# A change to a kernel

A Trainium2 kernel in Tile. Each change is traced through the code before it is run; then its result is given, and at the end why.

## The inputs

From the reference program:

~~~python
D_MODEL = 1024
BATCH = 1
SEQ = 1024
DEPTH = 1
DEC_BATCH = 8
DEC_SEQ = 1
PAST_LEN = 8192
PAGE_SIZE = 128
D_MIX = 2 * D_MODEL
HGRN_HEADS = 8
HGRN_DK = 128
HGRN_DV = 128
D_HGRN = HGRN_HEADS * HGRN_DV
HGRN_CHUNK = 64
SSM_HEADS = 16
SSM_HEAD_DIM = 64
D_SSM = SSM_HEADS * SSM_HEAD_DIM
SSM_STATE = 128
SSM_GROUPS = 2
SSM_CONV = 4
SSM_CHUNK = 128
CONV_DIM = D_SSM + 2 * SSM_GROUPS * SSM_STATE
DT_MIN = 0.001
DT_MAX = 0.1
D_FF = 2816
FFN_CONV = 3
EPS = 1e-6
IN_SIZES = (HGRN_HEADS * HGRN_DK, HGRN_HEADS * HGRN_DK, D_HGRN, D_HGRN, D_SSM, CONV_DIM, SSM_HEADS)
D_IN = sum(IN_SIZES)
kernel_name = 'hymba_hgrn2_mamba2_convffn_step'
~~~

The reference program's inputs, by name, type and shape:

~~~text
x_prompt: float32 [1, 1024, 1024]
x_sample: float32 [8, 1, 1024]
state_hgrn: float32 [1, 8, 8, 128, 128]
state_ssm: float32 [1, 8, 16, 64, 128]
state_conv_ssm: float32 [1, 8, 3, 1536]
state_conv_ffn: float32 [1, 8, 2, 2816]
norm1_w: float32 [1, 1024]
w_in: float32 [1, 1024, 6672]
hgrn_lb: float32 [2, 1024]
hgrn_norm_w: float32 [1, 128]
ssm_conv_w: float32 [1, 4, 1536]
ssm_conv_b: float32 [1, 1536]
ssm_dt_bias: float32 [1, 16]
ssm_a_log: float32 [1, 16]
ssm_d: float32 [1, 16]
ssm_norm_w: float32 [1, 1024]
w_out: float32 [1, 2048, 1024]
norm2_w: float32 [1, 1024]
w_up: float32 [1, 1024, 5632]
ffn_conv_w: float32 [1, 3, 2816]
ffn_conv_b: float32 [1, 2816]
w_down: float32 [1, 2816, 1024]
final_norm_w: float32 [1024]
~~~

## The kernel

This version passes the check below. Parts that the changes do not touch are left out, as marked.

~~~python
from contextlib import ExitStack
import concourse.bass as bass
import concourse.tile as tile
from concourse import mybir
from concourse._compat import with_exitstack
from concourse.masks import make_identity
F32 = mybir.dt.float32
F32R = mybir.dt.float32r
U8 = mybir.dt.uint8
AF = mybir.ActivationFunctionType
ALU = mybir.AluOpType
PSUM = bass.MemoryType.PSUM
DRAM = bass.MemoryType.DRAM
P = 128
DM = 1024
T = 1024
ND = 8
NT = T + ND
CH = 344
NCH = 3
KT = DM // P
H = 8
SH = 16
CHUNK = 128
NC = T // CHUNK
DFF = 2816
FT = DFF // P
# ... lines 28 to 35 stand in the diff
def hybrid_layer(
    ctx: ExitStack, tc: tile.TileContext,
    x_prompt, x_sample, state_hgrn, state_ssm, state_conv_ssm, state_conv_ffn,
    norm1_w, w_in, hgrn_lb, hgrn_norm_w, ssm_conv_w, ssm_conv_b, ssm_dt_bias,
    ssm_a_log, ssm_d, ssm_norm_w, w_out, norm2_w, w_up, ffn_conv_w, ffn_conv_b,
    w_down, final_norm_w,
    y_prompt, y_sample, hgrn_prompt, hgrn_sample, ssm_prompt, ssm_sample,
    cs_prompt, cs_sample, cf_prompt, cf_sample,
):
    nc = tc.nc
    V, A, G, PE, SP = nc.vector, nc.scalar, nc.gpsimd, nc.tensor, nc.sync
    const = ctx.enter_context(tc.tile_pool(name="const", bufs=1))
    wpool = ctx.enter_context(tc.tile_pool(name="wpool", bufs=2))
    small = ctx.enter_context(tc.tile_pool(name="small", bufs=2))
    psmm = ctx.enter_context(tc.tile_pool(name="psmm", bufs=3, space=PSUM))
    psmx = ctx.enter_context(tc.tile_pool(name="psmx", bufs=5, space=PSUM))
    dram = ctx.enter_context(tc.tile_pool(name="dscr", bufs=1, space=DRAM))
    cnt = [0]
# ... lines 54 to 76 stand in the diff
    xtm = []
    def load_x(i):
        n = P if i < 8 else ND
        xt = tl("big", "xt")[:, :DM]
        SP.dma_start(xt[:n], x_prompt[0, i * P:(i + 1) * P, :] if i < 8 else x_sample[:, 0, :])
        xtm.append((xt, i * P, n))
    def first_norm(tiles):
        xs = []
        for i in tiles:
            xt, t0, n = xtm[i]
            xn = [half("xn"), half("xn")]
            ss = small.tile([P, 4], F32, tag="ss", bufs=4, name=nm("ss"))
            for i in range(2):
                A.activation(xn[i][:n], xt[:n, i * 512:(i + 1) * 512], AF.Square, accum_out=ss[:n, i:i + 1])
            V.tensor_tensor(ss[:n, 2:3], ss[:n, 0:1], ss[:n, 1:2], op=ALU.add)
            A.activation(ss[:n, 3:4], ss[:n, 2:3], AF.Sqrt, bias=epsc[:n], scale=1.0 / DM)
            V.reciprocal(ss[:n, 3:4], ss[:n, 3:4])
            for i in range(2):
                V.tensor_scalar(xn[i][:n], xt[:n, i * 512:(i + 1) * 512], ss[:n, 3:4], None, op0=ALU.mult)
            xs.append((xn, t0, n))
        c0, c1 = xs[0][1], xs[-1][1] + xs[-1][2]
        for k in range(KT):
            tp = bank("tp")
            for xn, t0, n in xs:
                PE.transpose(tp[:, t0 - c0:t0 - c0 + n], xn[k // 4][:n, (k % 4) * P:(k % 4 + 1) * P], ident[:n, :n])
            A.activation(hT_hi[k][:, c0:c1], tp[:, :c1 - c0], AF.Copy, scale=col("n1", k))
            V.scalar_tensor_tensor(hT_lo[k][:, c0:c1], tp[:, :c1 - c0], col("n1", k),
                                   hT_hi[k][:, c0:c1].bitcast(F32), op0=ALU.mult, op1=ALU.subtract)
# ... lines 105 to 111 stand in the diff
                w += n
            A.copy(xT[:, i0 * P:i0 * P + w], tp[:, :w])
        SP.dma_start(xT_d[k], xT[:, :NT])
    ident = const.tile([P, P], F32, name="ident")
    make_identity(nc, ident)
    ones = const.tile([P, P], F32, name="ones")
    G.memset(ones, 1.0)
    tri = const.tile([P, P], F32, name="tri")
    G.affine_select(tri, ones, pattern=[[1, P]], compare_op=ALU.is_ge, fill=0.0, base=0, channel_multiplier=-1)
    epsc = const.tile([P, 1], F32, name="epsc")
    G.memset(epsc, EPS)
    def block_lower(dst, src, b):
        G.affine_select(
            dst.rearrange("p (c t) -> p c t", t=b), src.rearrange("p (c t) -> p c t", t=b),
            pattern=[[b, P // b], [0, b]], compare_op=ALU.is_gt, fill=0.0, base=0, channel_multiplier=-1)
    mge8 = const.tile([P, P], F32, name="mge8")
    block_lower(mge8, ones, 8)
    lowf = tl("e", "lowf")[:, :4 * P].rearrange("p (a t) -> p a t", t=P)
    block_lower(lowf[:, 1, :], ones, 1)
    block_lower(lowf[:, 2, :], ones, 2)
    block_lower(lowf[:, 3, :], ones, 4)
    mlev = const.tile([P, 3, P], U8, name="mlev")
    for i in range(3):
        nxt = lowf[:, i + 2, :] if i < 2 else mge8
        V.tensor_tensor(mlev[:, i, :], lowf[:, i + 1, :], nxt, op=ALU.subtract)
    vrows = tl("e", "vrows")[:, :2 * P].rearrange("p (a t) -> p a t", t=P)
    G.memset(vrows, 0.0)
# ... lines 139 to 145 stand in the diff
        load_x(i)
    r = vec("n1", norm1_w[0].rearrange("(a b) -> a b", b=P), 0, 0)
    r = vec("lb", hgrn_lb.rearrange("r (a b) -> (r a) b", b=P), 0, r)
    r = vec("cw", ssm_conv_w[0].rearrange("r (a b) -> (r a) b", b=P), 0, r)
    r = vec("cb", ssm_conv_b[0].rearrange("(a b) -> a b", b=P), 0, r)
    r = vec("hn", hgrn_norm_w, 0, r)
    r = vec("sn", ssm_norm_w[0].rearrange("(a b) -> a b", b=P), 0, r)
    r = vec("n2", norm2_w[0].rearrange("(a b) -> a b", b=P), 0, r)
    r = vec("fw", ffn_conv_w[0].rearrange("r (a b) -> (r a) b", b=P), 1, 0)
    r = vec("fb", ffn_conv_b[0].rearrange("(a b) -> a b", b=P), 1, r)
    vps = bank("vps")
    for i in range(2):
        PE.transpose(vps[:, i * P:(i + 1) * P], vrows[:, i, :], ident)
    vcol = const.tile([P, 2 * P], F32, name="vcol")
    V.tensor_copy(vcol, vps[:, :2 * P])
    def col(name, i=0):
        c = vlay[name] + i
        return vcol[:, c:c + 1]
    for i in range(3, 9):
        load_x(i)
    for tiles in ((0, 1, 2), (3, 4, 5), (6, 7, 8)):
        first_norm(tiles)
    def wload(src, kt, m=P):
        ws = wpool.tile([P, KT * P], F32, tag="ws", bufs=2, name=nm("ws"))
        wh = wpool.tile([P, KT * P], F32R, tag="wh", bufs=2, name=nm("wh"))
        wl = wpool.tile([P, KT * P], F32R, tag="wl", bufs=2, name=nm("wl"))
        n = kt * m
        SP.dma_start(ws[:, :n].rearrange("p (k m) -> p k m", m=m), src.rearrange("(k p) m -> p k m", p=P))
        A.copy(wh[:, :n], ws[:, :n])
        V.tensor_tensor(wl[:, :n], ws[:, :n], wh[:, :n].bitcast(F32), op=ALU.subtract)
        return (wh[:, :n].rearrange("p (k m) -> p k m", m=m), wl[:, :n].rearrange("p (k m) -> p k m", m=m))
    def prod(w, m0, m1, hi, lo, cs, s="mm"):
        ps = psmm.tile([P, 512], F32, tag="mm", name=nm(s))
        out = ps[:m1 - m0, :cs.stop - cs.start]
        kt = len(hi)
        for k in range(kt):
            mm(out, w[0][:, k, m0:m1], hi[k][:, cs], start=(k == 0), stop=False)
            mm(out, w[0][:, k, m0:m1], lo[k][:, cs], start=False, stop=False)
            mm(out, w[1][:, k, m0:m1], hi[k][:, cs], start=False, stop=(k == kt - 1))
        return out
    chunks = [slice(c * CH, (c + 1) * CH) for c in range(NCH)]
    def in_tile(off):
# ... lines 188 to 193 stand in the diff
    A.copy(wdt[:, :, 0:16], wdt_s)
    V.tensor_tensor(wdt[:, :, 16:32], wdt_s, wdt[:, :, 0:16].bitcast(F32), op=ALU.subtract)
    dtr = tl("e", "dtr")
    G.memset(dtr[:, :NT], 0.0)
    for c, cs in enumerate(chunks):
        ps = psmm.tile([P, 512], F32, tag="mm", name=nm("dt"))
        for k in range(KT):
            mm(ps[:32, :CH], wdt[:, k, :], hT_hi[k][:, cs], start=(k == 0), stop=False)
            mm(ps[:32, :CH], wdt[:, k, :], hT_lo[k][:, cs], start=False, stop=(k == KT - 1))
        A.copy(dtr[:32, cs], ps[:32, :CH])
    for k in range(KT):
        raw_T(k)
# ... lines 206 to 212 stand in the diff
        if i == 8:
            V.memset(dps[:, 128:NDT], 0.0)
        mm(dps[:n, i * 16:(i + 1) * 16], dtr[:, i * P:i * P + n], sel)
    bias_bc = const.tile([P, 16], F32, name="bias_bc")
    SP.dma_start(bias_bc, ssm_dt_bias.to_broadcast([P, 16]))
    alog_bc = const.tile([P, 16], F32, name="alog_bc")
    SP.dma_start(alog_bc, ssm_a_log.to_broadcast([P, 16]))
    d_bc = const.tile([P, 8], F32, name="d_bc")
    for h2 in range(2):
        SP.dma_start(d_bc[h2 * 64:(h2 + 1) * 64, :],
                     ssm_d.rearrange("o (j h) -> o h j", h=2)[:, h2, :].to_broadcast([64, 8]))
    def bc16(ap, n):
        return ap.unsqueeze(1).to_broadcast([P, n, 16])
    dt = const.tile([P, NDT], F32, name="dt")
    dt3 = dt.rearrange("p (c h) -> p c h", h=16)
    spx = tl("e", "spx")[:, :4 * NDT].rearrange("p (a t) -> p a t", t=NDT)
    xx, ee, s1, s2 = (spx[:, i, :] for i in range(4))
    V.tensor_tensor(xx.rearrange("p (c h) -> p c h", h=16), dps[:, :NDT].rearrange("p (c h) -> p c h", h=16),
                    bc16(bias_bc, 9), op=ALU.add)
    V.tensor_scalar(ee, xx, -1.0, None, op0=ALU.mult)
    V.tensor_tensor(ee, ee, xx, op=ALU.min)
    A.activation(ee, ee, AF.Exp)
    V.tensor_scalar(s1, ee, 2.0, None, op0=ALU.add)
    V.reciprocal(s1, s1)
    V.tensor_tensor(s1, s1, ee, op=ALU.mult)
    V.tensor_tensor(s2, s1, s1, op=ALU.mult)
    NTERM = 9
    V.tensor_scalar(ee, s2, 2.0 / (2 * NTERM + 1), 2.0 / (2 * NTERM - 1), op0=ALU.mult, op1=ALU.add)
    for i in range(NTERM - 2, -1, -1):
        V.tensor_tensor(ee, ee, s2, op=ALU.mult)
        V.tensor_scalar(ee, ee, 2.0 / (2 * i + 1), None, op0=ALU.add)
    V.tensor_tensor(ee, ee, s1, op=ALU.mult)
    V.scalar_tensor_tensor(dt, xx, 0.0, ee, op0=ALU.max, op1=ALU.add)
    av = const.tile([P, NDT], F32, name="av")
# ... lines 247 to 253 stand in the diff
    V.tensor_copy(cst, cps[:, 0:P])
    dec = const.tile([P, P], F32, name="dec")
    V.tensor_tensor(dec, cps[:, P:2 * P], cst, op=ALU.subtract)
# ... lines 257 to 263 stand in the diff
    A.activation(csT[:, 1, :], csT_ps[:, 0:P], AF.Exp)
    cs_d = dram.tile([2, P, P], F32, name="cs_d")
    for i in range(2):
        SP.dma_start(cs_d[i], csT[:, i, :])
# ... lines 268 to 274 stand in the diff
    dd_d = dram.tile([2, 16, ND], F32, name="dd_d")
    SP.dma_start(dd_d.rearrange("a h b -> (a h) b"), ddT)
    ddb = const.tile([P, 2, 8, ND], F32, name="ddb")
    for a in range(2):
# ... lines 279 to 324 stand in the diff
        def b64(t):
            return t[:, hc:hc + 8].unsqueeze(2).to_broadcast([P, 8, 64])
        def h64(t):
            return t.rearrange("p (h q) -> p h q", q=64)
        bg = bank("bg")
        PE.transpose(bg[:, 0:P], BT[g][:, tsl], ident)
        mm(bg[:, P:2 * P], BT[g][:, tsl], CT[g][:, tsl])
        bt = small.tile([P, 2, P], F32, tag="bt", name=nm("bt"))
        A.copy(bt[:, 0, :], bg[:, 0:P])
        V.tensor_tensor(bt[:, 1, :], bg[:, P:2 * P], tri, op=ALU.mult)
        xp = bank("xp")
        for i in range(4):
            PE.transpose(xp[:, i * P:(i + 1) * P], Xg[g][i][:, tsl], ident)
        xdt, xde = half("xdt"), half("xde")
        V.tensor_tensor(h64(xdt), h64(xp), b64(dt), op=ALU.mult)
        G.tensor_tensor(h64(xde), h64(xdt), b64(dec), op=ALU.mult)
        yd = bank("yd")
        for q in range(2):
            csb = half("csb")
            csb3 = csb.rearrange("p (h l) -> p h l", l=P)
            h0 = hc + q * 4
            SP.dma_start(csb, cs_d[0, h0:h0 + 4, :].rearrange("h l -> (h l)").unsqueeze(0).to_broadcast([P, 512]))
            for h in range(4):
                V.tensor_scalar(csb3[:, h, :], csb3[:, h, :], cst[:, h0 + h:h0 + h + 1], 0.0,
                                op0=ALU.subtract, op1=ALU.min)
# ... lines 350 to 359 left out
        if c:
# ... lines 361 to 366 left out
            yo = bank("yo")
            for i in range(4):
                mm(yo[:, i * P:(i + 1) * P], S[g][:, i * P:(i + 1) * P], CT[g][:, tsl])
            V.tensor_tensor(ecs, yo, ecs, op=ALU.mult)
            for i in range(4):
                G.tensor_tensor(Xc[i], Xc[i], ecs3[:, i, :], op=ALU.add)
        st = bank("st")
        mm(st, bt[:, 0, :], xde)
        if c:
            Sn = half("S")
            G.tensor_tensor(h64(Sn), h64(S[g]), b64(etot), op=ALU.mult)
            V.tensor_tensor(Sn, Sn, st, op=ALU.add)
        else:
            Sn = half("S")
            V.tensor_copy(Sn, st)
        S[g] = Sn
    def ssm_state_out(g):
        ps = bank("sT")
        for i in range(4):
            PE.transpose(ps[:, i * P:(i + 1) * P], S[g][:, i * P:(i + 1) * P], ident)
        so = half("so")
        V.tensor_copy(so, ps)
        SP.dma_start(ssm_prompt[0, 0, g * 8:(g + 1) * 8].rearrange("(i h) p n -> (h p) i n", h=2),
                     so.rearrange("p (i n) -> p i n", n=P))
    def d4(t):
# ... lines 392 to 404 stand in the diff
            xdec = Xg[g][i][:, T:NT]
# ... lines 406 to 412 stand in the diff
                SP.dma_start(d4(Sd), state_ssm[0, bs, 2 * j:2 * j + 2].rearrange("b h p n -> (h p) b n"))
                G.tensor_tensor(d4(Sd), d4(Sd), cb(ddb[:, 1, j, bs]), op=ALU.mult)
                V.tensor_tensor(d4(Bb), d4(Bb), cb(xdd[:, 0, bs]), op=ALU.mult)
                V.tensor_tensor(Sd, Sd, Bb, op=ALU.add)
                SP.dma_start(ssm_sample[0, bs, 2 * j:2 * j + 2].rearrange("b h p n -> (h p) b n"), d4(Sd))
                G.tensor_tensor(Cb, Sd, Cb, op=ALU.mult)
                V.tensor_reduce(xdd[:, 1, bs], d4(Cb), axis=mybir.AxisListType.X, op=ALU.add)
            V.scalar_tensor_tensor(xdec, xdec, d_bc[:, j:j + 1], xdd[:, 1, :], op0=ALU.mult, op1=ALU.add)
    def rstd_of(dst, ps, n):
        A.activation(dst, ps, AF.Ln, bias=epsc, scale=1.0 / n)
        A.activation(dst, dst, AF.Exp, scale=-0.5)
    def ssm_gate(g):
        acc = tl("g", "gacc")
        for i in range(4):
            j = g * 4 + i
            for c, cs, ps in in_tile(OFF_Z + j * P):
                Y = Xg[g][i][:, cs]
                sz = tl("z", "sz")
                A.activation(sz, ps, AF.Silu)
                V.tensor_tensor(Y, Y, sz, op=ALU.mult)
                if i == 0:
                    A.activation(acc[:, cs], Y, AF.Square)
                else:
# ... lines 436 to 442 stand in the diff
            j = g * 4 + i
            Y = Xg[g][i][:, :NT]
            V.scalar_tensor_tensor(Y, Y, col("sn", j), acc[:, :NT], op0=ALU.mult, op1=ALU.mult)
# ... lines 446 to 452 stand in the diff
            V.tensor_copy(csr[:11, :512], ps[:11, :])
            cl = slice(j0 * P, (j0 + 4) * P)
# ... lines 455 to 478 stand in the diff
    V.tensor_tensor(lbt[:, 1, :], vcol[:, lo0:lo0 + 8], lbt[:, 0, :], op=ALU.subtract)
    V.tensor_tensor(lbt[:, 2, :], vcol[:, lo1:lo1 + 8], lbt[:, 0, :], op=ALU.subtract)
    A.activation(lbt[:, 1:3, :], lbt[:, 1:3, :], AF.Exp)
    V.tensor_tensor(lbt[:, 3, :], lbt[:, 1, :], lbt[:, 2, :], op=ALU.add)
    V.reciprocal(lbt[:, 3, :], lbt[:, 3, :])
    V.tensor_tensor(lbt[:, 0, :], lbt[:, 1, :], lbt[:, 3, :], op=ALU.mult)
    V.tensor_scalar(lbt[:, 1, :], lbt[:, 0, :], -1.0, 1.0, op0=ALU.mult, op1=ALU.add)
    eye8 = const.tile([P, ND, ND], F32, name="eye8")
    G.memset(eye8, 1.0)
    G.affine_select(eye8, eye8, pattern=[[1, ND], [-1, ND]], compare_op=ALU.is_equal, fill=0.0, base=0,
                    channel_multiplier=0)
    vd_d = dram.tile([H, ND, P], F32, name="vd_d")
    def m4(m):
        return m.unsqueeze(1).to_broadcast([P, 4, P])
    blk = [slice(i * P, (i + 1) * P) for i in range(4)]
    def head(h):
        f, k, q, v, sg = (tl("big", n) for n in ("f", "k", "q", "v", "sg"))
        for c, cs, ps in in_tile(OFF_F + h * P):
            A.activation(f[:, cs], ps, AF.Sigmoid)
        V.tensor_scalar(f[:, :NT], f[:, :NT], lbt[:, 1, h:h + 1], lbt[:, 0, h:h + 1], op0=ALU.mult, op1=ALU.add)
        V.tensor_scalar(k[:, :NT], f[:, :NT], -1.0, 1.0, op0=ALU.mult, op1=ALU.add)
        for c, cs, ps in in_tile(OFF_Q + h * P):
# ... lines 501 to 518 stand in the diff
            V.tensor_tensor(d4(Sd), d4(Sd), cb(f[:, ds]), op=ALU.mult)
            G.tensor_tensor(Sd, Sd, vb, op=ALU.add)
            SP.dma_start(hgrn_sample[0, bs, h].rearrange("b k v -> k b v"), d4(Sd))
            for b in range(4):
# ... lines 523 to 534 stand in the diff
        vt, am, tt, ms, kt, SS, sq, big = ([None, None] for _ in range(8))
        for hf in range(2):
            vt[hf] = half("vt")
            ps = bank("vtp")
            for i in range(4):
                PE.transpose(ps[:, blk[i]], v[:, hf * 512 + i * P:hf * 512 + (i + 1) * P], ident)
            A.copy(vt[hf], ps)
        def scores(hf, s):
            ps = bank(s)
            for i in range(4):
                mm(ps[:, blk[i]], kh[hf][:, blk[i]], qh[hf][:, blk[i]])
            return ps
        for hf in range(2):
            am[hf], tt[hf] = half("am"), half("tt")
            ps = scores(hf, "a0")
            V.tensor_tensor(d4(am[hf]), d4(ps), m4(ident), op=ALU.mult)
            V.tensor_tensor(qh[hf], qh[hf], fh[hf], op=ALU.mult)
        Tc, toff = list(fh), 0
        for lv in range(7):
            hh = 1 << lv
            nb = 512 // (2 * hh)
            for hf in range(2):
                if lv < 3:
                    ps = scores(hf, "al")
                    V.copy_predicated(d4(am[hf]), m4(mlev[:, lv, :]), d4(ps))
                elif lv == 3:
                    big[hf] = scores(hf, "a8")
# ... lines 562 to 586 left out
        Sprev, before = None, [[], []]
        for hf in range(2):
# ... lines 589 to 592 left out
            for i in range(4):
                before[hf].append(Sprev)
                if Sprev is None:
                    V.tensor_copy(SS[hf][:, blk[i]], ps[:, blk[i]])
                else:
                    V.scalar_tensor_tensor(SS[hf][:, blk[i]], Sprev, Tc[hf][:, i:i + 1], ps[:, blk[i]],
                                           op0=ALU.mult, op1=ALU.add)
                Sprev = SS[hf][:, blk[i]]
        SP.dma_start(hgrn_prompt[0, 0, h], Sprev)
        for c, cs, ps in in_tile(OFF_G + h * P):
            A.activation(sg[:, cs], ps, AF.Silu)
        for hf in range(2):
            oh = sg[:, hf * 512:(hf + 1) * 512]
            ps = bank("o")
            for i in range(4):
                mm(ps[:, blk[i]], vt[hf][:, blk[i]], am[hf][:, blk[i]], stop=before[hf][i] is None)
                if before[hf][i] is not None:
                    mm(ps[:, blk[i]], before[hf][i], qh[hf][:, blk[i]], start=False)
            sq[hf] = half("sq")
            A.activation(sq[hf], ps, AF.Square)
            V.scalar_tensor_tensor(oh, ps, col("hn"), oh, op0=ALU.mult, op1=ALU.mult)
            ps = bank("hms")
            mm(ps, ones, sq[hf])
            rstd_of(sq[hf], ps, P)
            G.tensor_tensor(oh, oh, sq[hf], op=ALU.mult)
        oh = sg[:, T:NT]
        V.scalar_tensor_tensor(oh, od[:, 0, :], col("hn"), oh, op0=ALU.mult, op1=ALU.mult)
        V.tensor_tensor(oh, oh, od[:, 1, :], op=ALU.mult)
# ... lines 621 to 670 stand in the diff
    def ff_tile(j):
        ext = tl("e", "fext")
        G.memset(ext[:, 0:2], 0.0)
        dreg = ext[:, 2 + T:2 + T + 24].rearrange("p (b r) -> p b r", r=3)
        G.tensor_copy(dreg[:, :, 0:2], fbufT[:, j, :].rearrange("p (b r) -> p b r", r=2))
        w = wload(w_up[0, :, j * P:(j + 1) * P], KT)
        for c, cs in enumerate(chunks):
            ps = prod(w, 0, P, u_hi, u_lo, cs)
            e = min(cs.stop, T)
            V.tensor_tensor(ext[:, 2 + cs.start:2 + e], ps[:, :e - cs.start], rst[:, cs.start:e], op=ALU.mult)
            if c == 2:
                V.tensor_tensor(dreg[:, :, 2:3], ps[:, T - cs.start:].unsqueeze(2), rst[:, T:NT].unsqueeze(2),
                                op=ALU.mult)
                V.tensor_tensor(last10[:, j, :], ps[:, CH - 10:], rst[:, NT - 10:NT], op=ALU.mult)
        n = T + 24
        cacc = tl("e", "fcv")
        conv_tail(cacc, ext, 3, "fw", "fb", j, FT, n)
        A.activation(ext[:, :T], cacc[:, :T], AF.Silu)
        A.activation(ext[:, T:NT], cacc[:, T + 2:T + 24:3], AF.Silu)
        G.tensor_tensor(ext[:, :NT], ext[:, :NT], rst[:, :NT], op=ALU.mult)
        w = wload(w_up[0, :, DFF + j * P:DFF + (j + 1) * P], KT)
# ... lines 692 to 717 stand in the diff
        V.tensor_copy(cfr[:10, :nj * P], ps[:10, :nj * P])
        cl = slice(j0 * P, (j0 + nj) * P)
# ... lines 720 to 750 stand in the diff
            A.activation(ss[:n, 3:4], ss[:n, 2:3], AF.Sqrt, bias=epsc[:n], scale=1.0 / DM)
            V.reciprocal(ss[:n, 3:4], ss[:n, 3:4])
            for i in range(2):
# ... lines 754 to 760 stand in the diff
        'w_down', 'final_norm_w']
_OUTS = [(1, 1024, 1024), (8, 1, 1024), (1, 1, 8, 128, 128), (1, 8, 8, 128, 128), (1, 1, 16, 64, 128),
         (1, 8, 16, 64, 128), (1, 1, 3, 1536), (1, 8, 3, 1536), (1, 1, 2, 2816), (1, 8, 2, 2816)]
def kernel(**inputs):
    import numpy as _np
    import concourse.bacc as _bacc
    import concourse.tile as _tile
    from concourse import mybir as _mybir
# ... lines 769 to 771 left out
    for name in _INS:
        a = _np.ascontiguousarray(inputs[name])
        arrays[f"in_{name}_dram"] = a
        args.append(nc.dram_tensor(f"in_{name}_dram", a.shape, _mybir.dt.from_np(a.dtype), kind="ExternalInput").ap())
    for i, shape in enumerate(_OUTS):
        args.append(nc.dram_tensor(f"out_{i}_dram", shape, _mybir.dt.float32, kind="ExternalOutput").ap())
# ... lines 778 to 781 left out
~~~

## The check

Each version is built for the chip and then run in the instruction-level simulator with its race detector on. The run must end, and the outputs must be finite and agree with the reference within bounds. A version can fail by a data race, a semaphore race, a deadlock, NaN or inf, wrong values, a read of memory that it has not written, or a refusal by the build. The simulator fills memory that was never written with NaN and refuses most reads of bytes that still belong to an earlier tile. Tile gives a tile its slot at its first write; tiles of one tag take their slots in the order in which the code first writes them, while other ready work may be reordered; a deadlock over slots is found when the kernel is built. The race detector takes semaphore waits and drains, with what follows from them, as order. Queue order serves between TensorE's matmuls and transposes, except in the row-tile case below; on another engine it does not order a compute instruction's write after an earlier compute instruction's read, whatever the distance. It also counts as data races, when nothing orders them, two engines on one PSUM bank and 32-partition quadrant, reads included; two matmuls from different row tiles of one tiling mode into one bank and quadrant; and two Pool instructions in which different Q7 cores both read or both write the same 16 partitions, the cores being counted from each operand's start partition. A wait on an engine's compute instruction covers its earlier compute instructions. Most reads of SBUF or PSUM bytes last written under another tensor's name are refused, padding included.

## Change 1, to the kernel above

~~~diff
--- before.py
+++ after.py
@@ -28,8 +28,12 @@
 XT = 12
 EPS = 1e-6
 UW = 1060
-TAGS_A = {"hT": (NT, 16), "big": (1056, 10), "e": (UW, 2), "z": (CH, 3), "g": (NT, 1), "s": (512, 13), "d": (512, 4), "ld": (512, 2)}
-TAGS_B = {"x1": (NT, 8), "u": (NT, 16), "e": (UW, 3), "g": (NT, 1), "act": (NT, 12)}
+RND = 4
+NBANK = {"mx": 4, "nx": 1}
+HW = NT // 2
+QW = HW // 2
+TAGS = {"hT": (NT, 16), "big": (1056, 10), "e": (UW, 2), "z": (CH, 3), "g": (NT, 1), "s": (HW, 13),
+        "d": (HW, 4), "ld": (512, 2)}
 OFF_Q, OFF_F, OFF_I, OFF_G = 0, 1024, 2048, 3072
 OFF_Z, OFF_X, OFF_DT = 4096, 5120, 6656
 @with_exitstack
@@ -54,23 +58,16 @@
     def nm(s):
         cnt[0] += 1
         return f"{s}_{cnt[0]}"
-    stage = {}
-    def open_stage(key, tags):
-        stage["ctx"] = tc.tile_pool(name=key, bufs=1)
-        stage["pool"] = stage["ctx"].__enter__()
-        stage["tags"] = tags
-    def close_stage():
-        stage["ctx"].__exit__(None, None, None)
+    work = ctx.enter_context(tc.tile_pool(name="work", bufs=1))
     def tl(tag, name, dt=F32):
-        w, n = stage["tags"][tag]
-        return stage["pool"].tile([P, w], dt, tag=tag, bufs=n, name=nm(name))
+        w, n = TAGS[tag]
+        return work.tile([P, w], dt, tag=tag, bufs=n, name=nm(name))
     def half(name):
-        return tl("s", name)
-    def bank(s="mx"):
-        return psmx.tile([P, 512], F32, tag="mx", name=nm(s))
+        return tl("s", name)[:, :512]
+    def bank(s, tag="mx"):
+        return psmx.tile([P, 512], F32, tag=tag, bufs=NBANK[tag], name=nm(s))
     def mm(out, lhsT, rhs, start=True, stop=True):
         PE.matmul(out, lhsT, rhs, start=start, stop=stop)
-    open_stage("mixers", TAGS_A)
     xT_d = dram.tile([KT, P, NT], F32, name="xT_d")
     hT_hi = [tl("hT", "hh", F32R) for _ in range(KT)]
     hT_lo = [tl("hT", "hl", F32R) for _ in range(KT)]
@@ -105,7 +102,7 @@
     def raw_T(k):
         xT = tl("e", "xT")
         for i0 in (0, 4, 8):
-            tp = bank("xtp")
+            tp = bank("xtp", "nx")
             w = 0
             for xt, t0, n in xtm[i0:i0 + 4]:
                 PE.transpose(tp[:, w:w + n], xt[:n, k * P:(k + 1) * P], ident[:n, :n])
@@ -139,7 +136,7 @@
     vlay = {}
     def vec(name, ap2d, half, row):
         n = ap2d.shape[0]
-        SP.dma_start(vrows[row:row + n, half, :], ap2d)
+        G.dma_start(vrows[row:row + n, half, :], ap2d)
         vlay[name] = half * P + row
         return row + n
     for i in range(3):
@@ -188,6 +185,51 @@
         w = wload(w_in[0, :, off:off + P], KT)
         for c, cs in enumerate(chunks):
             yield c, cs, prod(w, 0, P, hT_hi, hT_lo, cs)
+    def conv_state(src2d, nrow, ntile, name):
+        out = const.tile([P, ntile, nrow], F32, name=name)
+        for j0 in range(0, ntile, 4):
+            nj = min(4, ntile - j0)
+            rt = half("rt")
+            SP.dma_start(rt[:nrow, :nj * P], src2d[:, j0 * P:(j0 + nj) * P])
+            ps = bank("cst", "nx")
+            for j in range(nj):
+                PE.transpose(ps[:, j * nrow:(j + 1) * nrow], rt[:nrow, j * P:(j + 1) * P], ident[:nrow, :nrow])
+            V.tensor_copy(out[:, j0:j0 + nj, :], ps[:, :nj * nrow].rearrange("p (j r) -> p j r", r=nrow))
+        return out
+    bufT = conv_state(state_conv_ssm[0].rearrange("b r d -> (b r) d"), 24, XT, "bufT")
+    Xg = [[None] * 4 for _ in range(2)]
+    BT, CT, S = [None, None], [None, None], [None, None]
+    last11 = const.tile([P, XT, 11], F32, name="last11")
+    mix_d = dram.tile([16, P, NT], F32, name="mix_d")
+    bc_d = dram.tile([4, ND, P], F32, name="bc_d")
+    def conv_tail(acc, ext, nw, wname, bname, j, ntile, n):
+        V.tensor_scalar(acc[:, :n], ext[:, :n], col(wname, j), col(bname, j), op0=ALU.mult, op1=ALU.add)
+        for q in range(1, nw):
+            V.scalar_tensor_tensor(acc[:, :n], ext[:, q:q + n], col(wname, q * ntile + j), acc[:, :n],
+                                   op0=ALU.mult, op1=ALU.add)
+    def xbc_tile(j):
+        ext = tl("e", "ext")
+        G.memset(ext[:, 0:3], 0.0)
+        dreg = ext[:, 3 + T:3 + T + 32].rearrange("p (b r) -> p b r", r=4)
+        G.tensor_copy(dreg[:, :, 0:3], bufT[:, j, :].rearrange("p (b r) -> p b r", r=3))
+        for c, cs, ps in in_tile(OFF_X + j * P):
+            e = min(cs.stop, T)
+            A.copy(ext[:, 3 + cs.start:3 + e], ps[:, :e - cs.start])
+            if c == 2:
+                V.tensor_copy(dreg[:, :, 3:4], ps[:, T - cs.start:].unsqueeze(2))
+                V.tensor_copy(last11[:, j, :], ps[:, CH - 11:])
+        n = T + 32
+        acc = tl("big", "xbc")
+        conv_tail(acc, ext, 4, "cw", "cb", j, XT, n)
+        A.activation(acc[:, :T], acc[:, :T], AF.Silu)
+        A.activation(acc[:, T:NT], acc[:, T + 3:T + 32:4], AF.Silu)
+        return acc
+    def ssm_in(g):
+        BT[g] = xbc_tile(8 + g)
+        CT[g] = xbc_tile(10 + g)
+        for i in range(4):
+            Xg[g][i] = xbc_tile(g * 4 + i)
+    ssm_in(0)
     wdt_s = tl("e", "wdt_s")[:, :KT * 16].rearrange("p (k m) -> p k m", m=16)
     wdt = const.tile([P, KT, 32], F32R, name="wdt")
     SP.dma_start(wdt_s, w_in[0, :, OFF_DT:OFF_DT + 16].rearrange("(k p) m -> p k m", p=P))
@@ -206,7 +248,7 @@
     sel = const.tile([P, 16], F32, name="sel")
     G.memset(sel, 0.0)
     V.tensor_tensor(sel, ident[:, 0:16], ident[:, 16:32], op=ALU.add)
-    dps = bank("dps")
+    dps = bank("dps", "nx")
     NDT = 9 * 16
     for i in range(9):
         n = P if i < 8 else ND
@@ -247,7 +289,7 @@
     A.activation(alog_bc, alog_bc, AF.Exp)
     V.tensor_scalar(alog_bc, alog_bc, -1.0, None, op0=ALU.mult)
     V.tensor_tensor(av.rearrange("p (c h) -> p c h", h=16), dt3, bc16(alog_bc, 9), op=ALU.mult)
-    cps = bank("cps")
+    cps = bank("cps", "nx")
     mm(cps[:, 0:P], tri, av[:, 0:P])
     mm(cps[:, P:2 * P], ones, av[:, 0:P])
     cst = const.tile([P, P], F32, name="cst")
@@ -257,7 +299,7 @@
     A.activation(dec, dec, AF.Exp)
     etot = const.tile([P, P], F32, name="etot")
     A.activation(etot, cps[:, P:2 * P], AF.Exp)
-    csT_ps = bank("csT")
+    csT_ps = bank("csT", "nx")
     PE.transpose(csT_ps[:, 0:P], cst, ident)
     csT = tl("e", "csT")[:, :2 * P].rearrange("p (a t) -> p a t", t=P)
     A.copy(csT[:, 0, :], csT_ps[:, 0:P])
@@ -268,7 +310,7 @@
     ddx = const.tile([ND, 2, 16], F32, name="ddx")
     V.tensor_copy(ddx[:, 0, :], dt[:ND, P:NDT])
     A.activation(ddx[:, 1, :], av[:ND, P:NDT], AF.Exp)
-    dd_ps = bank("dd")
+    dd_ps = bank("dd", "nx")
     PE.transpose(dd_ps[:32, :ND], ddx.rearrange("p a h -> p (a h)"), ident[:ND, :ND])
     ddT = const.tile([32, ND], F32, name="ddT")
     V.tensor_copy(ddT, dd_ps[:32, :ND])
@@ -279,46 +321,6 @@
         for h2 in range(2):
             SP.dma_start(ddb[h2 * 64:(h2 + 1) * 64, a],
                          dd_d[a].rearrange("(j h) b -> h j b", h=2)[h2:h2 + 1].to_broadcast([64, 8, ND]))
-    def conv_state(src2d, nrow, ntile, name):
-        out = const.tile([P, ntile, nrow], F32, name=name)
-        per = 512 // nrow
-        for j0 in range(0, ntile, 8):
-            nj = min(8, ntile - j0)
-            rt = wpool.tile([P, DM], F32, tag="ws", bufs=2, name=nm("rt"))
-            SP.dma_start(rt[:nrow, :nj * P], src2d[:, j0 * P:(j0 + nj) * P])
-            ps = bank("cst")
-            for j in range(nj):
-                PE.transpose(ps[:, j * nrow:(j + 1) * nrow], rt[:nrow, j * P:(j + 1) * P], ident[:nrow, :nrow])
-            V.tensor_copy(out[:, j0:j0 + nj, :], ps[:, :nj * nrow].rearrange("p (j r) -> p j r", r=nrow))
-        return out
-    bufT = conv_state(state_conv_ssm[0].rearrange("b r d -> (b r) d"), 24, XT, "bufT")
-    Xg = [[None] * 4 for _ in range(2)]
-    BT, CT, S = [None, None], [None, None], [None, None]
-    last11 = const.tile([P, XT, 11], F32, name="last11")
-    mix_d = dram.tile([16, P, NT], F32, name="mix_d")
-    bc_d = dram.tile([4, ND, P], F32, name="bc_d")
-    def conv_tail(acc, ext, nw, wname, bname, j, ntile, n):
-        V.tensor_scalar(acc[:, :n], ext[:, :n], col(wname, j), col(bname, j), op0=ALU.mult, op1=ALU.add)
-        for q in range(1, nw):
-            V.scalar_tensor_tensor(acc[:, :n], ext[:, q:q + n], col(wname, q * ntile + j), acc[:, :n],
-                                   op0=ALU.mult, op1=ALU.add)
-    def xbc_tile(j):
-        ext = tl("e", "ext")
-        G.memset(ext[:, 0:3], 0.0)
-        dreg = ext[:, 3 + T:3 + T + 32].rearrange("p (b r) -> p b r", r=4)
-        G.tensor_copy(dreg[:, :, 0:3], bufT[:, j, :].rearrange("p (b r) -> p b r", r=3))
-        for c, cs, ps in in_tile(OFF_X + j * P):
-            e = min(cs.stop, T)
-            A.copy(ext[:, 3 + cs.start:3 + e], ps[:, :e - cs.start])
-            if c == 2:
-                V.tensor_copy(dreg[:, :, 3:4], ps[:, T - cs.start:].unsqueeze(2))
-                V.tensor_copy(last11[:, j, :], ps[:, CH - 11:])
-        n = T + 32
-        acc = tl("big", "xbc")
-        conv_tail(acc, ext, 4, "cw", "cb", j, XT, n)
-        A.activation(acc[:, :T], acc[:, :T], AF.Silu)
-        A.activation(acc[:, T:NT], acc[:, T + 3:T + 32:4], AF.Silu)
-        return acc
     def ssd_step(g, c):
         tsl = slice(c * P, (c + 1) * P)
         hc = c * 16 + g * 8
@@ -392,13 +394,14 @@
         return t.rearrange("p (b n) -> p b n", n=P)
     def cb(t):
         return t.unsqueeze(2).to_broadcast([P, 4, P])
-    def ssm_decode(g):
-        bcps = bank("bc")
+    def decode_bc(g):
+        bcps = bank("bc", "nx")
         for i, src in enumerate((BT[g], CT[g])):
             PE.transpose(bcps[:ND, i * P:(i + 1) * P], src[:, T:NT], ident)
         bcr = small.tile([ND, 2 * P], F32, tag="bcr", bufs=1, name=nm("bcr"))
         V.tensor_copy(bcr, bcps[:ND, :2 * P])
         SP.dma_start(bc_d[2 * g:2 * g + 2].rearrange("i b n -> b i n"), bcr.rearrange("b (i n) -> b i n", n=P))
+    def ssm_decode(g):
         for i in range(4):
             j = g * 4 + i
             xdd = small.tile([P, 2, ND], F32, tag="xdd", name=nm("xdd"))
@@ -406,7 +409,7 @@
             V.tensor_tensor(xdd[:, 0, :], xdec, ddb[:, 0, j, :], op=ALU.mult)
             for b0 in (0, 4):
                 bs = slice(b0, b0 + 4)
-                Bb, Cb = tl("d", "Bb"), tl("d", "Cb")
+                Bb, Cb = tl("d", "Bb")[:, :512], tl("d", "Cb")[:, :512]
                 for t_, r in ((Bb, 2 * g), (Cb, 2 * g + 1)):
                     SP.dma_start(t_, bc_d[r, bs].rearrange("b n -> (b n)").unsqueeze(0).to_broadcast([P, 512]))
                 Sd = tl("ld", "Sd")
@@ -436,7 +439,7 @@
                     A.activation(sz, Y, AF.Square)
                     G.tensor_tensor(acc[:, cs], acc[:, cs], sz, op=ALU.add)
         for c, cs in enumerate(chunks):
-            ps = bank("ms")
+            ps = bank("ms", "nx")
             mm(ps[:, :CH], ones, acc[:, cs])
             rstd_of(acc[:, cs], ps[:, :CH], 512)
         for i in range(4):
@@ -446,7 +449,7 @@
             SP.dma_start(mix_d[8 + j], Y)
     def ssm_conv_state():
         for j0 in range(0, XT, 4):
-            ps = bank("l11")
+            ps = bank("l11", "nx")
             for j in range(4):
                 PE.transpose(ps[:11, j * P:(j + 1) * P], last11[:, j0 + j, :], ident)
             csr = small.tile([16, 512], F32, tag="csr", bufs=1, name=nm("csr"))
@@ -455,24 +458,17 @@
             SP.dma_start(cs_prompt[0, 0, :, cl], csr[0:3, :512])
             SP.dma_start(cs_sample[0, :, 2, cl], csr[3:11, :512])
         SP.dma_start(cs_sample[0, :, 0:2, :], state_conv_ssm[0, :, 1:3, :])
-    def ssm_in(g):
-        BT[g] = xbc_tile(8 + g)
-        CT[g] = xbc_tile(10 + g)
-        for i in range(4):
-            Xg[g][i] = xbc_tile(g * 4 + i)
     def ssd(g):
         for c in range(NC):
             ssd_step(g, c)
         ssm_state_out(g)
-    ssm_in(0)
     ssd(0)
+    decode_bc(0)
     ssm_in(1)
+    ssd(1)
+    decode_bc(1)
     ssm_decode(0)
     ssm_gate(0)
-    ssd(1)
-    ssm_conv_state()
-    ssm_decode(1)
-    ssm_gate(1)
     lbt = const.tile([P, 4, 8], F32, name="lbt")
     lo0, lo1 = vlay["lb"], vlay["lb"] + 8
     V.tensor_tensor(lbt[:, 0, :], vcol[:, lo0:lo0 + 8], vcol[:, lo1:lo1 + 8], op=ALU.max)
@@ -501,18 +497,18 @@
             A.activation(q[:, cs], ps, AF.Silu)
         for c, cs, ps in in_tile(OFF_I + h * P):
             A.copy(v[:, cs], ps)
-        dps = bank("vd")
+        dps = bank("vd", "nx")
         PE.transpose(dps[:ND, :P], v[:, T:NT], ident)
         vd = small.tile([ND, P], F32, tag="vd", name=nm("vd"))
         V.tensor_copy(vd, dps[:ND, :P])
         SP.dma_start(vd_d[h], vd)
         qb = small.tile([P, ND, ND], F32, tag="qb", name=nm("qb"))
         V.tensor_tensor(qb, eye8, q[:, T:NT].unsqueeze(2).to_broadcast([P, ND, ND]), op=ALU.mult)
-        ops = bank("od")
+        ops = bank("od", "nx")
         for b0 in (0, 4):
             bs = slice(b0, b0 + 4)
             ds = slice(T + b0, T + b0 + 4)
-            Sd, vb = tl("ld", "Sh"), tl("d", "vb")
+            Sd, vb = tl("ld", "Sh"), tl("d", "vb")[:, :512]
             SP.dma_start(d4(Sd), state_hgrn[0, bs, h].rearrange("b k v -> k b v"))
             SP.dma_start(vb, vd_d[h, bs].rearrange("b n -> (b n)").unsqueeze(0).to_broadcast([P, 512]))
             G.tensor_tensor(d4(vb), d4(vb), cb(k[:, ds]), op=ALU.mult)
@@ -523,12 +519,12 @@
                 mm(ops[:ND, :P], qb[:, b0 + b, :], d4(Sd)[:, b, :], start=(b0 + b == 0), stop=(b0 + b == ND - 1))
         odr = small.tile([ND, P], F32, tag="odr", name=nm("odr"))
         V.tensor_copy(odr, ops[:ND, :P])
-        dps = bank("odp")
+        dps = bank("odp", "nx")
         PE.transpose(dps[:, :ND], odr, ident[:ND, :ND])
         od = small.tile([P, 2, ND], F32, tag="dsq", name=nm("od"))
         V.tensor_copy(od[:, 0, :], dps[:, :ND])
         A.activation(od[:, 1, :], dps[:, :ND], AF.Square)
-        dps = bank("dms")
+        dps = bank("dms", "nx")
         mm(dps[:, :ND], ones, od[:, 1, :])
         rstd_of(od[:, 1, :], dps[:, :ND], P)
         qh, kh, fh = ([t[:, hf * 512:(hf + 1) * 512] for hf in range(2)] for t in (q, k, f))
@@ -621,50 +617,52 @@
         SP.dma_start(mix_d[h], sg[:, :NT])
     for h in range(H):
         head(h)
-    close_stage()
-    open_stage("mlp", TAGS_B)
+        if h == 0:
+            ssm_decode(1)
+            ssm_gate(1)
+            ssm_conv_state()
     xT = [None] * KT
-    def split(src, tag, n=NT):
-        hi, lo = tl(tag, "sh", F32R), tl(tag, "sl", F32R)
-        A.copy(hi[:, :n], src)
-        V.tensor_tensor(lo[:, :n], src, hi[:, :n].bitcast(F32), op=ALU.subtract)
-        return hi, lo
+    def split(src, hi, lo):
+        A.copy(hi, src)
+        V.tensor_tensor(lo, src, hi.bitcast(F32), op=ALU.subtract)
     for r0 in (8, 12, 0, 4):
         hi, lo = [], []
         for k in range(4):
-            mt = wpool.tile([P, NT], F32, tag="ws", bufs=2, name=nm("mt"))
-            SP.dma_start(mt, mix_d[r0 + k])
-            a, b = split(mt, "u")
-            hi.append(a)
-            lo.append(b)
+            hi.append(tl("hT", "mh", F32R))
+            lo.append(tl("hT", "ml", F32R))
+        for c, cs in enumerate(chunks):
+            for k in range(4):
+                mt = tl("z", "mt")
+                SP.dma_start(mt, mix_d[r0 + k, :, cs])
+                split(mt, hi[k][:, cs], lo[k][:, cs])
         for m in range(0, KT, 2):
             w = wload(w_out[0, r0 * P:(r0 + 4) * P, m * P:(m + 2) * P], 4, 2 * P)
             for mm_ in range(2):
                 if r0 == 8:
-                    xT[m + mm_] = tl("x1", "x1")
+                    xT[m + mm_] = tl("big", "x1")
                     SP.dma_start(xT[m + mm_][:, :NT], xT_d[m + mm_])
                 for c, cs in enumerate(chunks):
                     ps = prod(w, mm_ * P, (mm_ + 1) * P, hi, lo, cs)
                     V.tensor_tensor(xT[m + mm_][:, cs], xT[m + mm_][:, cs], ps, op=ALU.add)
-    acc = tl("g", "n2acc")
+    rst = tl("g", "n2r")
     u_hi, u_lo = [], []
     for k in range(KT):
-        if k == 0:
-            A.activation(acc[:, :NT], xT[k][:, :NT], AF.Square)
-        else:
-            sq = tl("e", "n2sq")
-            A.activation(sq[:, :NT], xT[k][:, :NT], AF.Square)
-            G.tensor_tensor(acc[:, :NT], acc[:, :NT], sq[:, :NT], op=ALU.add)
-        hi, lo = tl("u", "uh", F32R), tl("u", "ul", F32R)
-        A.activation(hi[:, :NT], xT[k][:, :NT], AF.Copy, scale=col("n2", k))
-        V.scalar_tensor_tensor(lo[:, :NT], xT[k][:, :NT], col("n2", k), hi[:, :NT].bitcast(F32),
-                               op0=ALU.mult, op1=ALU.subtract)
+        hi, lo = tl("hT", "uh", F32R), tl("hT", "ul", F32R)
+        for c, cs in enumerate(chunks):
+            A.activation(hi[:, cs], xT[k][:, cs], AF.Copy, scale=col("n2", k))
+            V.scalar_tensor_tensor(lo[:, cs], xT[k][:, cs], col("n2", k), hi[:, cs].bitcast(F32),
+                                   op0=ALU.mult, op1=ALU.subtract)
+            if k == 0:
+                A.activation(rst[:, cs], xT[k][:, cs], AF.Square)
+            else:
+                sq = tl("z", "n2sq")
+                A.activation(sq, xT[k][:, cs], AF.Square)
+                G.tensor_tensor(rst[:, cs], rst[:, cs], sq, op=ALU.add)
         u_hi.append(hi)
         u_lo.append(lo)
-    rst = acc
     for c, cs in enumerate(chunks):
-        ps = bank("n2ms")
-        mm(ps[:, :CH], ones, acc[:, cs])
+        ps = bank("n2ms", "nx")
+        mm(ps[:, :CH], ones, rst[:, cs])
         rstd_of(rst[:, cs], ps[:, :CH], DM)
     fbufT = conv_state(state_conv_ffn[0].rearrange("b r d -> (b r) d"), 16, FT, "fbufT")
     last10 = const.tile([P, FT, 10], F32, name="last10")
@@ -692,26 +690,38 @@
         for c, cs in enumerate(chunks):
             ps = prod(w, 0, P, u_hi, u_lo, cs)
             V.tensor_tensor(ext[:, cs], ext[:, cs], ps, op=ALU.mult)
-        return split(ext[:, :NT], "act")
-    RND = 4
-    r0 = 0
-    while r0 < FT:
+        tags = ["d"] if j % RND == RND - 1 else ["s"]
+        act = []
+        for i in range(2):
+            hi, lo = tl(tags[0], "ah", F32R), tl(tags[0], "al", F32R)
+            split(ext[:, i * HW:(i + 1) * HW], hi, lo)
+            act.append((hi, lo))
+        return act
+    quarters = [slice(c * QW, (c + 1) * QW) for c in range(4)]
+    def down(w, kt, msl, acts, c):
+        ps = psmm.tile([P, 512], F32, tag="mm", name=nm("dn"))[:, :QW]
+        qs = slice((c % 2) * QW, (c % 2 + 1) * QW)
+        for k in range(kt):
+            hi, lo = acts[k][c // 2]
+            wh, wl = w(k)
+            mm(ps, wh[:, msl], hi[:, qs], start=(k == 0), stop=False)
+            mm(ps, wh[:, msl], lo[:, qs], start=False, stop=False)
+            mm(ps, wl[:, msl], hi[:, qs], start=False, stop=(k == kt - 1))
+        return ps
+    for r0 in range(0, FT, RND):
         nk = min(RND, FT - r0)
-        last = r0 + nk == FT
         acts = [ff_tile(r0 + i) for i in range(nk)]
-        hi, lo = [a for a, _ in acts], [b for _, b in acts]
         rows = slice(r0 * P, (r0 + nk) * P)
-        if not last:
+        if r0 + nk < FT:
             for m in range(0, KT, 2):
-                w = wload(w_down[0, rows, m * P:(m + 2) * P], nk, 2 * P)
-                for mm_ in range(2):
-                    for c, cs in enumerate(chunks):
-                        ps = prod(w, mm_ * P, (mm_ + 1) * P, hi, lo, cs)
-                        V.tensor_tensor(xT[m + mm_][:, cs], xT[m + mm_][:, cs], ps, op=ALU.add)
-        r0 += nk
+                wh, wl = wload(w_down[0, rows, m * P:(m + 2) * P], nk, 2 * P)
+                for i in range(2):
+                    for c, cs in enumerate(quarters):
+                        ps = down(lambda k: (wh[:, k, :], wl[:, k, :]), nk, slice(i * P, (i + 1) * P), acts, c)
+                        V.tensor_tensor(xT[m + i][:, cs], xT[m + i][:, cs], ps, op=ALU.add)
     for j0 in range(0, FT, 4):
         nj = min(4, FT - j0)
-        ps = bank("l10")
+        ps = bank("l10", "nx")
         for j in range(nj):
             PE.transpose(ps[:10, j * P:(j + 1) * P], last10[:, j0 + j, :], ident)
         cfr = small.tile([16, 512], F32, tag="csr", bufs=1, name=nm("cfr"))
@@ -720,31 +730,27 @@
         SP.dma_start(cf_prompt[0, 0, :, cl], cfr[0:2, :nj * P])
         SP.dma_start(cf_sample[0, :, 1, cl], cfr[2:10, :nj * P])
     SP.dma_start(cf_sample[0, :, 0, :], state_conv_ffn[0, :, 1, :])
-    wd = [tl("u", "wd", F32R) for _ in range(2 * nk)]
-    fw = tl("u", "fw")
+    fw = tl("big", "fw")
     SP.dma_start(fw[:, :DM], final_norm_w.unsqueeze(0).to_broadcast([P, DM]))
+    wd = []
     for k in range(nk):
         ws = wpool.tile([P, KT * P], F32, tag="ws", bufs=2, name=nm("ws"))
         SP.dma_start(ws, w_down[0, (FT - nk + k) * P:(FT - nk + k + 1) * P, :])
-        A.copy(wd[2 * k][:, :DM], ws)
-        V.tensor_tensor(wd[2 * k + 1][:, :DM], ws, wd[2 * k][:, :DM].bitcast(F32), op=ALU.subtract)
-    for cs in (slice(0, 256), slice(256, 512), slice(512, 768), slice(768, NT)):
+        hi, lo = tl("hT", "wdh", F32R), tl("hT", "wdl", F32R)
+        split(ws, hi[:, :DM], lo[:, :DM])
+        wd.append((hi, lo))
+    t0 = 0
+    for c, cs in enumerate(quarters):
         for m in range(KT):
-            ps = psmm.tile([P, 512], F32, tag="mm", name=nm("dn"))
-            out = ps[:, :cs.stop - cs.start]
-            msl = slice(m * P, (m + 1) * P)
-            for k in range(nk):
-                mm(out, wd[2 * k][:, msl], hi[k][:, cs], start=(k == 0), stop=False)
-                mm(out, wd[2 * k][:, msl], lo[k][:, cs], start=False, stop=False)
-                mm(out, wd[2 * k + 1][:, msl], hi[k][:, cs], start=False, stop=(k == nk - 1))
-            V.tensor_tensor(xT[m][:, cs], xT[m][:, cs], out, op=ALU.add)
-        for t0 in range(cs.start, cs.stop, P):
+            ps = down(lambda k: wd[k], nk, slice(m * P, (m + 1) * P), acts, c)
+            V.tensor_tensor(xT[m][:, cs], xT[m][:, cs], ps, op=ALU.add)
+        while t0 < NT and min(t0 + P, NT) <= cs.stop:
             n = min(P, NT - t0)
             tb = [bank("fin"), bank("fin")]
-            ss = small.tile([P, 4], F32, tag="fss", name=nm("fss"))
-            ot = wpool.tile([P, DM], F32, tag="ws", bufs=2, name=nm("ot"))
+            ss = small.tile([P, 4], F32, tag="ss", bufs=4, name=nm("fss"))
+            ot = tl("e", "ot")[:, :DM]
             for k in range(KT):
-                PE.transpose(tb[k // 4][:n, (k % 4) * P:(k % 4 + 1) * P], xT[k][:, t0:t0 + n], ident)
+                PE.transpose(tb[k // 4][:n, blk[k % 4]], xT[k][:, t0:t0 + n], ident)
             for i in range(2):
                 A.activation(ot[:n, i * 512:(i + 1) * 512], tb[i][:n, :], AF.Square, accum_out=ss[:n, i:i + 1])
             V.tensor_tensor(ss[:n, 2:3], ss[:n, 0:1], ss[:n, 1:2], op=ALU.add)
@@ -754,7 +760,7 @@
                 V.scalar_tensor_tensor(ot[:n, i * 512:(i + 1) * 512], tb[i][:n, :], ss[:n, 3:4],
                                        fw[:n, i * 512:(i + 1) * 512], op0=ALU.mult, op1=ALU.mult)
             SP.dma_start(y_prompt[0, t0:t0 + n, :] if t0 < T else y_sample[:, 0, :], ot[:n])
-    close_stage()
+            t0 += n
 _INS = ['x_prompt', 'x_sample', 'state_hgrn', 'state_ssm', 'state_conv_ssm', 'state_conv_ffn',
         'norm1_w', 'w_in', 'hgrn_lb', 'hgrn_norm_w', 'ssm_conv_w', 'ssm_conv_b', 'ssm_dt_bias',
         'ssm_a_log', 'ssm_d', 'ssm_norm_w', 'w_out', 'norm2_w', 'w_up', 'ffn_conv_w', 'ffn_conv_b',
~~~

### Trace

1. The diff, in order.
   - Constants: TAGS replaces TAGS_A and TAGS_B. "s" and "d" go to width HW = 516, "big" stays (1056, 10), "e" is (1060, 2), and NBANK splits PSUM into mx 4 and nx 1.
   - Stage pools become one pool `work`; `half` slices to 512; `bank` takes a tag.
   - raw_T uses nx.
   - `vec` issues its DMA from `G`.
   - `conv_state`, `conv_tail`, `xbc_tile` and `ssm_in` move up, just after `in_tile`. `bufT` is built there from tag "s", and `ssm_in(0)` is called there.
   - dps, cps, csT and dd move to nx.
   - `ssm_decode` is split, with `decode_bc` taken out; ms and l11 move to nx.
   - The mixer order changes: ssd(0), decode_bc(0), ssm_in(1), ssd(1), decode_bc(1), decode and gate 0. Group 1's decode and gate come after head 0.
   - Head banks "vd", "od", "odp" and "dms" move to nx.
   - The out projection, norm 2 and FFN are retagged onto hT, z, big, s and d.
   - `down` works on quarters of 258; the tail takes fw from "big" and ot from "e".

2. Space. The old peak was stage B: 8·4128 + 16·4128 + 3·4240 + 4128 + 12·4128 = 33024 + 66048 + 12720 + 4128 + 49536 = 165456 bytes. The new pool is 66048 + 42240 + 8480 + 4128 + 4128 + 13·2064 (26832) + 4·2064 (8256) + 4096 = 164208. Rounding the 17 half-width slots up by 16 bytes adds 272, and rounding the other widths adds less. The "ws" slot loses its NT-wide users (4128 to 4096 bytes), and "fss" folds into "ss". The total does not exceed the old one. PSUM is 3 + 4 + 1 = 8 banks, exactly full.

3. Tag nx with one buffer: is any nx tile still live when the next is first written? In raw_T each "xtp" is read by `A.copy(xT[...], tp[:, :w])` before the next. "dps" is last read in the xx add, before "cps". "cps" is last read by the etot activation, before "csT". In `head`, "vd", "od", "odp" and "dms" each have their readers before the next bank call. In code order the live count is 1 throughout, so nx closes.

4. `vec` on `G`: `G.memset(vrows, 0.0)` and the row DMAs touch the same tile, and the DMA's dependence on the memset is tracked by Tile as a write after a write. The operand is a plain fp32 copy, which the GpSimd queue may issue. The PE transposes of vrows depend on the DMAs. It closes there.

5. `conv_state`: `rt = half("rt")` holds 512 columns and nj ≤ 4, so `rt[:nrow, :nj*P]` reaches at most column 512. For bufT the trips are j0 = 0, 4, 8 with nj = 4, and the transposes fill ps columns 0 to 95. For fbufT the last trip has j0 = 20, nj = 2. Every byte read is written by the DMA.

6. Tag "big" around the moved `ssm_in(0)`. `load_x(i)` does `xt = tl("big", "xt")` for i = 0 to 8, so nine of the ten slots are taken. Their readers are the `first_norm` calls and raw_T: `for xt, t0, n in xtm[i0:i0 + 4]: PE.transpose(..., xt[:n, k * P:(k + 1) * P], ...)`. Each xt is read for every k from 0 to 7, so none is released before raw_T(7). The calls `for k in range(KT): raw_T(k)` stand after the wdt and dtr code, which now follows `ssm_in(0)`. Before the change `ssm_in(0)` came well after raw_T.
   Running ssm_in(0): xbc_tile(8) does `acc = tl("big", "xbc")`, first written in conv_tail, and takes the tenth slot. It lives on as BT[0]. xbc_tile(10) needs an eleventh slot for CT[0], and its conv_tail must wait until an xt is released, that is until all of raw_T has read it.

7. Question: may the scheduler run raw_T ahead of the blocked conv_tail, as other ready work? raw_T begins with `xT = tl("e", "xT")`, and "e" has two slots, first written in code order. That order is now ext(8), ext(10), ext(0), ext(1), ext(2), ext(3), wdt_s, dtr, then xT for k = 0.
   - ext(8) is filled, consumed by its conv_tail, and released.
   - ext(10) is filled; its reader conv_tail cannot write acc, so ext(10) keeps its slot.
   - ext(0) takes the other slot. Its acc comes after CT[0] in the order of "big", so its conv_tail also waits.
   - ext(1) finds no "e" slot. Everything behind it in "e" waits, xT of raw_T(0) included.
   
   The cycle: CT[0]'s slot waits for an xt release; that needs raw_T; raw_T needs an "e" slot behind ext(1); ext(1) needs ext(10) or ext(0) released; those need the acc tiles in "big". Earlier "e" tiles (lowf, vrows) have readers before this point and do not hold the slots. No instruction outside the cycle frees either tag, as `first_norm` alone does not release an xt.

8. The other "big" windows. At ssm_in(1), decode_bc(0) has made the last read of BT[0] and CT[0], leaving Xg[0] with 4; 4 + 6 = 10 fits. At head(0), gate 0 has released Xg[0] and decode_bc(1) released BT[1] and CT[1], leaving 4 + 5 = 9. At the tail there are 8 x1 plus fw = 9. These close.

9. The FFN: for j % 4 = 0, 1, 2 the "s" tag holds 3·4 = 12 of 13, and j % 4 = 3 takes 4 of 4 in "d". The last round, j = 20, 21, takes 8 in "s". Quarter c reads `acts[k][c // 2]` at (c % 2)·258, inside the 516 written columns. For hT, 16 u tiles are released after the last ff_tile, so four wd tiles fit. Final norm blocks: t0 = 0, 128 after the first quarter (stop 258), and the last has n = 8 at t0 = 1024. All consistent.

10. Weighing: values, space and banks hold up in the printed lines. The cycle between "big" and "e" rests on slot counts and code order alone, holds for every schedule, and is met at build time when slots are assigned. The forecast is a deadlock found by the build.

Verdict before the run: it deadlocks (chance of passing: 3 in 100).

### Result

The version deadlocked.

~~~text
DeadlockException: Deadlock detected!
Tile Sd_431_2869 (needed by I-2870, InstDMACopy from kernel.py::416) is waiting for a slot of tag 'ld' of pool 'work' (bufs=2); all of that tag's slots are held by Sd_424_2842, Sd_427_2854.
Tile ext_110_697 (needed by I-698, InstMemset from kernel.py::212) is waiting for a slot of tag 'e' of pool 'work' (bufs=2); all of that tag's slots are held by ext_102_601, ext_94_505.
Tile xbc_101_594 (needed by I-595, InstTensorScalarPtr from kernel.py::206) is waiting for a slot of tag 'big' of pool 'work' (bufs=10); all of that tag's slots are held by xbc_93_498, xt_19_115, xt_20_117, xt_21_119, xt_23_135, xt_24_137, xt_25_139, xt_26_141, xt_27_143, xt_28_145.
Tile mm_122_802 (needed by I-803, InstMatmult from kernel.py::70) is waiting for a slot of tag 'mm' of pool 'psmm' (bufs=3); all of that tag's slots are held by mm_114_706, mm_115_732, mm_116_758.
Tile xtp_141_1053 (needed by I-1054, InstMatmult from kernel.py::108) is waiting for a slot of tag 'nx' of pool 'psmx' (bufs=1); all of that tag's slots are held by xtp_140_1047.
Tile wh_277_1768 (needed by I-1771, InstTensorCopy from kernel.py::171) is waiting for a slot of tag 'wh' of pool 'wpool' (bufs=2); all of that tag's slots are held by wh_120_797, wh_128_893.
Tile ws_292_1959 (needed by I-1962, InstDMACopy from kernel.py::170) is waiting for a slot of tag 'ws' of pool 'wpool' (bufs=2); all of that tag's slots are held by ws_276_1767, ws_284_1863.
If the tiles on a line above must be live at the same time, raise bufs= for their tag or give some of them another tag.
  line 784, in kernel: with _tile.TileContext(nc) as tc:
~~~

## Trying a fix

Steps 6 and 7 found it: `xbc_101` is CT[0], facing nine `xt` and `xbc_93` in "big"; `ext_102` and `ext_94` hold "e", which `ext_110` awaits. Running the `raw_T` loop before `ssm_in(0)` releases every `xt` while keeping `ssm_in(0)` early.

~~~diff
--- before.py
+++ after.py
@@ -230,4 +230,6 @@
         for i in range(4):
             Xg[g][i] = xbc_tile(g * 4 + i)
+    for k in range(KT):
+        raw_T(k)
     ssm_in(0)
     wdt_s = tl("e", "wdt_s")[:, :KT * 16].rearrange("p (k m) -> p k m", m=16)
@@ -244,6 +246,4 @@
             mm(ps[:32, :CH], wdt[:, k, :], hT_lo[k][:, cs], start=False, stop=(k == KT - 1))
         A.copy(dtr[:32, cs], ps[:32, :CH])
-    for k in range(KT):
-        raw_T(k)
     sel = const.tile([P, 16], F32, name="sel")
     G.memset(sel, 0.0)
~~~

The `xT` tiles now precede every `ext` in "e", and `raw_T` needs only `xtm`, `ident`, "e" and one "nx" bank, so all nine `xt` retire before CT[0] needs a slot. Group 0 then holds six of ten "big" slots. No tile or byte is added. What remains is a fault the build stop hid, chiefly in left-out lines that use four "mx" banks or the wider "s" and "d" slots; the printed windows fit. Chance of passing: 80 in 100.

The patched version passed the check.

The run confirms that placing the `raw_T` loop before `ssm_in(0)` in the code removes the deadlock; the patched version was not run on a chip. The patch cures the fault for the check and gives up the freedom to start the `ext` tiles before the `xT` tiles in "e". By the same slot counts, moving `ssm_in(0)` below the old loop should also serve; that was not run. The forecast's "needs only" omits `xT_d`. Its doubt about left-out lines was a guess.

## Why change 1 failed

The rule that decides the case comes from the stated check: tiles of one tag are first written in code order. A reader whose release would free one tag can therefore be held behind a blocked tile of another. In the starting kernel the `raw_T` loop stood ahead of `ssm_in(0)`, so every x tile had its last reader before the mixer tiles asked for slots.

On a chip. The build stops while the instructions are being ordered, so no program exists and nothing reaches a chip.

The trace in hindsight. The forecast of the trace was right. Step 7 decided it, after step 6 had counted nine x tiles plus one xbc against ten slots. The recounts agree: 165456 and 164208 bytes, 3 + 4 + 1 banks, 4 + 6 = 10 "big" slots at `ssm_in(1)`, 12 of 13 "s" slots. The failing build reaches none of the later claims in steps 8 and 9. The patched version keeps every width and slot count in `TAGS` and `NBANK`, so its pass bears out that those counts suffice.

To carry over. When a call that allocates from a nearly full tag is moved ahead of the last readers of that tag's tiles, check whether those readers themselves need a slot, of that tag or another, that comes behind tiles which the moved call cannot release until it gets its own slots, since first writes follow code order per tag.
